# A change to a kernel

A Trainium2 kernel in raw Bass. Each change is traced through the code before it is run; then its result is given, and at the end why.

## The inputs

From the reference program:

~~~python
D_MODEL = 1024
BATCH = 1
SEQ = 256
DEPTH = 2
N_A_LAYERS = DEPTH // 2
N_B_LAYERS = DEPTH - N_A_LAYERS
POOL_WINDOWS = (2, 4, 8, 16)
N_POOL_GROUPS = len(POOL_WINDOWS)
POOL_GROUP = D_MODEL // N_POOL_GROUPS
HEAD_DIM = 64
N_HEADS = D_MODEL // HEAD_DIM
MOBA_BLOCK = 256
MOBA_TOPK = 3
Q_BLOCK = 128
NUM_BUCKETS = 32
MAX_DISTANCE = 128
D_FF = -(-8 * D_MODEL // (3 * 256)) * 256
EPS = 1e-6
N_MIXERS = 4
N_HEADS_GROUP = D_MODEL // (N_MIXERS * HEAD_DIM)
GROUP_WIDTH = N_HEADS_GROUP * HEAD_DIM
MIX_WIDTH = N_MIXERS * GROUP_WIDTH
Q_BLK = 128
GRID_W = 64
NA_ROWS = 8
NA_COLS = 16
DIFF_QK_DIM = HEAD_DIM // 2
DIL_PATTERNS = ((128, 1), (512, 4), (2048, 16))
MLA_Q_RANK = D_MODEL // 4
MLA_KV_RANK = D_MODEL // 8
MLA_NOPE = HEAD_DIM
MLA_ROPE = HEAD_DIM // 2
MLA_V = HEAD_DIM
ROPE_THETA = 10000.0
T5_BUCKETS = 32
T5_MAX_DIST = 1024
T5_HEADS = 2 * N_HEADS_GROUP
D_FF_2 = ((8 * D_MODEL + 3 * 256 - 1) // (3 * 256)) * 256
_drawn_inputs = setup_inputs
def setup_inputs(seed=0):
    out = dict(first_inputs(seed))
    for name, value in second_inputs(seed + 1).items():
        if name != "x":
            out[name + "_2"] = value
    return out
def setup_inputs(seed=0):
    import zlib
    import numpy as np
    out = dict(_drawn_inputs(seed))
    spreads = {}
    factors = {'kv_norm': 2.668, 'na_rpb_2': 4.45, 'mla_q_norm_2': 8.0, 'mla_kv_norm_2': 6.864}
    for name, (base, spread) in spreads.items():
        noise = np.random.default_rng([zlib.crc32(name.encode()), seed]).standard_normal(out[name].shape)
        drawn = base * np.exp(spread * noise) if base else spread * noise
        out[name] = __import__('jax').numpy.asarray(drawn.astype(out[name].dtype))
    for name, factor in factors.items():
        out[name] = (out[name] * factor).astype(out[name].dtype)
    return out
~~~

## The kernel

This version passes the check below. Parts that the changes do not touch are left out, as marked.

~~~python
import math
from contextlib import ExitStack
import numpy as np
import concourse.bass as bass
from concourse import mybir
F32 = mybir.dt.float32
F32R = mybir.dt.float32r
ALU = mybir.AluOpType
ACT = mybir.ActivationFunctionType
AX_X = mybir.AxisListType.X
P = 128
T = 256
D = 1024
TT = T // P
KC = D // P
HALF = 512
DFF = 2816
FB = 256
NB = DFF // FB
# ... lines 20 to 31 left out
POOL_U = 0
FFN_U = [1, 50, 98, 146]
# ... lines 34 to 49 left out
def shape_constants():
# ... lines 51 to 76 left out
    first = np.clip(c - 8, 0, 48)[:, None]
# ... lines 78 to 86 left out
def moba_script():
    def unit(n):
        return [("unit", n), ("split", n + 2), ("proj", n)]
# ... lines 90 to 93 left out
        return [("S", i) for i in x] + [("N", i) for i in x]
    def TH(*x):
        return [("T", i) for i in x]
    for g in range(4):
        i = 4 * g
# ... lines 99 to 105 stand in the diff
    def unit(n):
        return [("unit", n), ("split", n + 2), ("proj", n)]
    def S(*x):
        return [("S", i) for i in x]
    def N(*x):
# ... lines 111 to 113 left out
    def V(*x):
        return [("V", i) for i in x]
    s += unit(0) + unit(1) + unit(2) + [("mla_T",)] + unit(3) + [("mla_B",), ("mla_G",)] + unit(4)
    s += S(0, 1) + N(0, 1) + unit(5)
    s += TH(0, 1) + S(2, 3) + N(2, 3) + unit(6)
    s += TH(2, 3) + S(4, 5) + N(4, 5) + V(0, 1, 2, 3) + [("O", 0)] + S(6, 7) + N(6, 7) + unit(7)
    s += TH(4, 5) + S(8, 9) + N(8, 9) + TH(6, 7) + V(4, 5) + S(10, 11) + N(10, 11) + unit(8)
    s += TH(8, 9) + S(12, 13) + N(12, 13) + V(6, 7) + [("O", 1)] + V(8, 9) + S(14, 15) + N(14, 15) + unit(9)
# ... lines 122 to 128 stand in the diff
    with ctx:
        def sb(name, shape, dt=F32):
            return ctx.enter_context(nc.sbuf_tensor(name, shape, dt))
        def sem(name):
            return ctx.enter_context(nc.semaphore(name))
        raw = sb("raw", [P, SLOTS, UNIT])
# ... lines 135 to 140 left out
        h_hi, h_lo = h_both[:, :, 0, :], h_both[:, :, 1, :]
        o_hi = sb("o_hi", [P, KC, T], F32R)
        o_lo = sb("o_lo", [P, KC, T], F32R)
# ... lines 144 to 148 left out
        pr = sb("pr", [P, 8, 2, T])
        pt = sb("pt", [P, 4, 2 * T])
        ident = sb("ident", [P, P])
# ... lines 152 to 184 left out
        gate32 = pr[:, 4, :, :]
        up32 = pr[:, 5, :, :]
# ... lines 187 to 197 left out
        banks = ctx.enter_context(nc.psum_tensor("bank", [P, 8, HALF], F32))
        bank = [banks[:, i, :] for i in range(8)]
        ACC = [4, 5, 6, 7]
        vec_dram = nc.dram_tensor("vec_scratch", [24, SEQ_D], F32, kind="Internal")
        rpb_dram = nc.dram_tensor("rpb_scratch", [120, P], F32, kind="Internal")
        raw_in = [sem(f"raw_in{i}") for i in range(SLOTS)]
        hi_ready, lo_ready, units_used = sem("hi_ready"), sem("lo_ready"), sem("units_used")
        x_in = sem("x_in")
        small_in, scale_in, pool_scaled = sem("small_in"), sem("scale_in"), sem("pool_scaled")
        table_in, onehot_in = sem("table_in"), sem("onehot_in")
        layer_in = [sem("layer_in0"), sem("layer_in1")]
        gains_in = [sem("gains_in0"), sem("gains_in1")]
        band_in = sem("band_in")
        scratch_out, bias_in, bias2_in, na_in = sem("scratch_out"), sem("bias_in"), sem("bias2_in"), sem("na_in")
        na_ready = sem("na_ready")
        consts_set, pad_set, vec_done, vec_out = sem("consts_set"), sem("pad_set"), sem("vec_done"), sem("vec_out")
        x_ready, squares, msq_ready, rstd_ready = sem("x_ready"), sem("squares"), sem("msq_ready"), sem("rstd_ready")
        xn_ready, xT_ready, hT_hi, hT_lo = sem("xn_ready"), sem("xT_ready"), sem("hT_hi"), sem("hT_lo")
        acc_ready = sem("acc_ready")
        scaled_ready = sem("scaled_ready")
# ... lines 218 to 223 stand in the diff
        out_hi, out_lo = sem("out_hi"), sem("out_lo")
        mla_sq, mla_ms, mla_rs, mla_lat, mla_t, mla_tT = (sem("mla_sq"), sem("mla_ms"), sem("mla_rs"),
                                                          sem("mla_lat"), sem("mla_t"), sem("mla_tT"))
        kv_sum, kv_mean, kv_rsqrt, kv_bcast, kv_lat = sem("kv_sum"), sem("kv_mean"), sem("kv_rsqrt"), sem("kv_bcast"), sem("kv_lat")
        mla_g, mla_rope, mla_qk, mla_copied = sem("mla_g"), sem("mla_rope"), sem("mla_qk"), sem("mla_copied")
        d_sq, d_red, d_ms, d_rs, d_n = sem("d_sq"), sem("d_red"), sem("d_ms"), sem("d_rs"), sem("d_n")
        lam_r, lam_x, lam_done, vchain = sem("lam_r"), sem("lam_x"), sem("lam_done"), sem("vchain")
        pool_d, rpb_in, ones_set = sem("pool_d"), sem("rpb_in"), sem("ones_set")
        fin, stored = sem("fin"), sem("stored")
        NORM_X = {0: 0, 1: 1, 2: 2, 3: 2, 4: 3, 5: 4, 6: 5, 7: 6, 8: 7, 9: 8, 10: 9}
        XN_NO = {0: 0, 1: 1, 2: 2, 3: 3, 4: 4, 6: 5, 7: 6, 8: 7, 9: 8}
        HT_NO = {0: 0, 1: 1, 2: 2, 3: 3, 4: 4, 6: 5, 7: 6, 8: 7, 9: 8}
# ... lines 236 to 247 left out
        OUT_LO = [[4, 5, 6, 7], [8, 9, 10, 11]]
# ... lines 249 to 255 left out
        for l in range(2):
            i0, q0, _ = stage_items(l)
            nt = 0
            for ev in mix_script():
                if ev[0] == "T":
                    first = item_of_head(ev[1])
# ... lines 262 to 290 left out
        MIX_OUT_CHUNK = [6, 0, 2, 4]
# ... lines 292 to 308 left out
        def _(sp):
            def load(src, n, b=0, slot=None):
                if not (isinstance(n, int) and n < SLOTS and isinstance(b, int)):
                    sp.wait_ge(lo_ready, n - 2 + 3 * b)
                s = slot_of(n)
                dst = raw[:, s, :]
                if tuple(src.shape)[1:] == (KC, 160):
                    dst = raw[:, s, 0:KC * 160]
                dst = dst.rearrange("p (k n) -> p k n", k=src.shape[1])
# ... lines 318 to 402 left out
            def load_na(l, r):
                for h in range(4):
                    off = ((l * 4 + h) * 15 + 4 + r) * P
# ... lines 406 to 412 left out
            for l in range(2):
                for n in range(15):
# ... lines 415 to 421 left out
                    if n == 5 and l == 0:
                        for i, dst in ((0, bias_diff), (1, bias_dil)):
                            sp.dma_start(dst, bass.AP(vec_dram, (16 + 4 * i) * SEQ_D, [[1, P], [SEQ_D, 4], [1, 384]])).then_inc(bias2_in, 16)
# ... lines 425 to 443 left out
        def _(pool):
# ... lines 445 to 454 left out
            def mask_na(l):
# ... lines 456 to 458 left out
                for q in range(2):
                    for h in range(4):
                        v = bias_na[:, q, h, :].rearrange("p (a b) -> p a b", a=4)
                        pool.tensor_tensor(v, v, nmask[:, :].unsqueeze(1).broadcast_to([P, 4, 64]), ALU.add).then_inc(na_ready, 1)
# ... lines 463 to 482 left out
        def _(act):
            def split(n, b=0):
                s = slot_of(n)
                if n == POOL_U:
                    act.wait_ge(pool_scaled, 1)
                else:
                    act.wait_ge(raw_in[s], 16 * (n // SLOTS + 1 + b))
                if not (isinstance(b, int) and n + 3 * b < SLOTS):
                    act.wait_ge(units_used, n - 2 + 3 * b)
                if n in (MIX_U[0] + 1, MIX_U[1] + 1):
                    for dst, src in kr_parts(whi[:, s, :], raw[:, s, :]):
                        i = act.activation(dst, src, ACT.Copy)
                    i.then_inc(hi_ready, 1)
                else:
                    act.activation(whi[:, s, :], raw[:, s, :], ACT.Copy).then_inc(hi_ready, 1)
# ... lines 498 to 505 left out
                act.activation(junk[:, :], x[:, t, h * HALF:(h + 1) * HALF], ACT.Square, scale=1.0 / 32,
                               accum_out=ssq[:, t, h:h + 1]).then_inc(squares, 1)
            def h_out(j, t, h):
                dst = o_hi if j == 3 else h_hi
# ... lines 510 to 550 stand in the diff
                n = u0 + 3 * (NB - 1)
                split(n + 1)
                split(n + 2)
                silu(NB - 1)
                if n + 3 < N_UNITS:
                    split(n + 3)
            def proj_copy(no, n, dst, bk, scale=1.0):
                act.wait_ge(units_used, n + 1)
                act.activation(dst, bk, ACT.Copy, scale=scale).then_inc(proj_out, 1)
# ... lines 560 to 568 left out
            def pt_copy(q, head, width):
# ... lines 570 to 572 left out
                act.activation(pt[:, head % 4, 0:width], bank[2 + q % 2][:, 0:width], ACT.Copy).then_inc(pt_ready, 1)
            def o_copy(no, nheads, bk, chunk):
                act.wait_ge(pv_done, nheads)
                act.activation(o_hi[:, chunk:chunk + 2, :], bank[bk][:, :].rearrange("p (c k) -> p c k", c=2),
                               ACT.Copy).then_inc(out_hi, 1)
# ... lines 578 to 580 left out
            for i, nr in enumerate((16, 4, 4)):
                act.wait_ge(vec_done, i + 1)
                act.activation(vecs[0:nr, i, 0:SEQ_D], bank[4 + i][0:nr, :], ACT.Copy).then_inc(vec_out, 1)
            for k in range(4):
# ... lines 585 to 588 left out
                act.activation(h_hi[:, 2 * k:2 * k + 2, :], bank[k][:, :].rearrange("p (c k) -> p c k", c=2),
                               ACT.Copy).then_inc(hT_hi, 1)
            split(2)
            ffn(0)
            for ev in moba_script():
# ... lines 594 to 600 left out
                elif k == "proj" and ev[1] < 12:
# ... lines 602 to 604 left out
                    if n < 2:
                        dst = kg[:, 0] if n else vg[:, 0]
# ... lines 607 to 625 left out
            def mix(l):
# ... lines 627 to 659 left out
                for ev in mix_script():
# ... lines 661 to 663 left out
                    elif k == "proj":
# ... lines 665 to 677 left out
                        elif n < 11:
                            g, kind = (n - 2) // 3, (n - 2) % 3
                            par = (g + 1) % 2
                            dst = (kg, qg, vg)[kind][:, par].rearrange("p a b -> p (a b)")
# ... lines 682 to 730 left out
        def _(dve):
# ... lines 732 to 736 left out
            def split(n, b=0):
                s = slot_of(n)
                dve.wait_ge(hi_ready, n + 1 + 3 * b)
                if n in (MIX_U[0] + 1, MIX_U[1] + 1):
                    parts = zip(kr_parts(wlo[:, s, :], raw[:, s, :]), kr_parts(whi[:, s, :], raw[:, s, :]))
                    for (dst, src), (hi, _) in parts:
                        i = dve.tensor_tensor(dst, src, hi.bitcast(F32), ALU.subtract)
                    i.then_inc(lo_ready, 1)
                else:
                    dve.tensor_tensor(wlo[:, s, :], raw[:, s, :], whi[:, s, :].bitcast(F32), ALU.subtract).then_inc(lo_ready, 1)
            def add_residual(version, t, h):
                if (t, h) == (1, 1):
                    dve.wait_ge(units_used, LAST_U[version] + 1)
                else:
                    dve.wait_ge(acc_ready, 3 * ACC_NO[version] + 2 * t + h + 1)
                xs = x[:, t, h * HALF:(h + 1) * HALF]
                acc = bank[ACC[2 * t + h]][:, :]
                dve.tensor_tensor(xs, xs, acc, ALU.add).then_inc(x_ready, 1)
            def mean_square(version, t):
                dve.wait_ge(squares, part_no(version, t, 1) + 1)
                if version:
                    dve.wait_ge(rstd_ready, tile_no(version - 1, t) + 1)
                dve.tensor_scalar(msq[:, t:t + 1], ssq[:, t, 0:1], ssq[:, t, 1:2], EPS, ALU.add, ALU.add).then_inc(msq_ready, 1)
            def normalise(j, t, h):
                if (t, h) == (0, 0):
                    dve.wait_ge(gains_in[j % 2], 16 * (j // 2 + 1))
                dve.wait_ge(rstd_ready, tile_no(NORM_X[j], t) + 1)
                if j in XN_NO and XN_NO[j] > 1:
                    dve.wait_ge(xT_ready, 4 * (HT_NO[j] - 2) + 2 * t + 2)
                cols = slice(h * HALF, (h + 1) * HALF)
                dst = x if j == 5 else xn
                done = x_ready if j == 5 else fin if j == 10 else xn_ready
                dve.scalar_tensor_tensor(out=dst[:, t, cols], in0=x[:, t, cols], scalar=rstd[:, t:t + 1],
                                         in1=gains[:, j % 2, cols], op0=ALU.mult, op1=ALU.mult).then_inc(done, 1)
            def h_lo_out(j, t, h):
                dst, hi = (o_lo, o_hi) if j == 3 else (h_lo, h_hi)
                dve.wait_ge(hT_hi, 4 * HT_NO[j] + 2 * t + h + 1)
                cols = (slice(None), slice(4 * h, 4 * h + 4), slice(t * P, (t + 1) * P))
                dve.tensor_tensor(dst[cols], bank[2 * t + h][:, :].rearrange("p (c k) -> p c k", c=4),
                                  hi[cols].bitcast(F32), ALU.subtract).then_inc(hT_lo, 1)
            def norm(j):
                v = NORM_X[j]
                add_residual(v, 0, 0)
                add_residual(v, 0, 1)
                mean_square(v, 0)
                if v in AFTER_FFN:
                    normalise(j, 0, 0)
                    normalise(j, 0, 1)
                    add_residual(v, 1, 0)
                    h_lo_out(j, 0, 0)
                    add_residual(v, 1, 1)
                    h_lo_out(j, 0, 1)
                    mean_square(v, 1)
                else:
                    add_residual(v, 1, 0)
                    add_residual(v, 1, 1)
                    normalise(j, 0, 0)
                    mean_square(v, 1)
                    normalise(j, 0, 1)
                normalise(j, 1, 0)
                normalise(j, 1, 1)
                for t in range(1 if v in AFTER_FFN else 0, TT):
                    for h in range(2):
                        h_lo_out(j, t, h)
            def split_half(n, part):
                s = slot_of(n)
                cols = slice(part * UNIT // 2, (part + 1) * UNIT // 2)
                if part == 0:
                    dve.wait_ge(hi_ready, n + 1)
                i = dve.tensor_tensor(wlo[:, s, cols], raw[:, s, cols], whi[:, s, cols].bitcast(F32), ALU.subtract)
                if part:
                    i.then_inc(lo_ready, 1)
# ... lines 809 to 825 left out
            def lambdas():
# ... lines 827 to 832 left out
                for l in range(2):
                    init = 0.8 - 0.6 * math.exp(-0.3 * l)
                    dve.wait_ge(lam_x, l + 1)
                    dve.tensor_scalar(neglam[:, l:l + 1], lam_e[:, l, 1:2], lam_e[:, l, 0:1], -init, ALU.subtract, ALU.add)
# ... lines 837 to 866 stand in the diff
                    lo = o_lo[:, 2 * par:2 * par + 2, :].rearrange("p a b -> p (a b)")
                    if not isinstance(b, int) or b >= 2:
                        dve.wait_ge(units_used, u0 - 1 + 3 * b)
                    dve.tensor_copy(hi, act32).then_inc(act_hi, 1)
                    dve.wait_ge(act_hi, e0 + b + 1)
                    dve.tensor_tensor(lo, act32, hi.bitcast(F32), ALU.subtract).then_inc(act_ready, 1)
                def last_glu():
                    b = NB - 1
                    up3, sil3, act3 = pr[:, 5, :, :], pr[:, 0, :, :], pr[:, 1, :, :]
                    dve.wait_ge(units_used, u0 + 1 + 3 * b)
                    dve.wait_ge(glu_ready, e0 + b)
                    dve.wait_ge(silu_ready, e0 + b + 1)
                    dve.wait_ge(act_ready, e0 + b)
                    for t in range(TT):
                        tok = slice(t * P, (t + 1) * P)
                        i = dve.tensor_reduce(up3[:, :, tok], halves(2)[:, :, tok, :], AX_X, ALU.add)
                        if t == 0:
                            then_wait(i)
                            then_wait(dve.tensor_tensor(act3[:, :, tok], sil3[:, :, tok], up3[:, :, tok], ALU.mult))
# ... lines 886 to 892 stand in the diff
                            dve.wait_ge(act_hi, e0 + b + 1)
# ... lines 894 to 903 stand in the diff
                    split(u0 + 2, b)
# ... lines 905 to 911 stand in the diff
                n = u0 + 3 * (NB - 1)
                split(n + 1)
                sum_gate(NB - 1)
                split(n + 2)
# ... lines 916 to 932 left out
            def normal(i, width0=T, lam=None):
# ... lines 934 to 941 left out
                else:
                    then_wait(dve.tensor_scalar(rsum[:, s, :], rsum[:, s, :], lam, None, ALU.mult))
# ... lines 944 to 948 left out
            def o_low(no, bk, chunk):
                dve.wait_ge(out_hi, no + 1)
                dve.tensor_tensor(o_lo[:, chunk:chunk + 2, :], bank[bk][:, :].rearrange("p (c k) -> p c k", c=2),
                                  o_hi[:, chunk:chunk + 2, :].bitcast(F32), ALU.subtract).then_inc(out_lo, 1)
# ... lines 953 to 963 left out
            dve.tensor_tensor(w, w, scale, ALU.mult).then_inc(pool_scaled, 1)
            for k in range(4):
                if k == 1:
                    split(0)
                dve.wait_ge(hT_hi, k + 1)
                dve.tensor_tensor(h_lo[:, 2 * k:2 * k + 2, :], bank[k][:, :].rearrange("p (c k) -> p c k", c=2),
                                  h_hi[:, 2 * k:2 * k + 2, :].bitcast(F32), ALU.subtract).then_inc(hT_lo, 1)
# ... lines 971 to 1047 left out
            def mix(l):
# ... lines 1049 to 1055 left out
                for ev in mix_script():
# ... lines 1057 to 1079 left out
                    elif k == "mla_B":
                        dve.wait_ge(kv_bcast, l + 1)
                        then_wait(dve.tensor_copy(latT[:, 2, :], bank[3][:, 0:T]))
                        dve.scalar_tensor_tensor(out=latT[:, 2, :], in0=bank[5][:, 0:T], scalar=mlag[:, l, 2:3], in1=latT[:, 2, :],
                                                 op0=ALU.mult, op1=ALU.mult).then_inc(kv_lat, 1)
# ... lines 1085 to 1117 left out
                    elif k == "diff_stats":
                        dve.wait_ge(d_sq, l + 1)
                        dve.tensor_reduce(dsq[:, :], dsquare.rearrange("p (g n) -> p g n", n=HD), AX_X, ALU.add).then_inc(d_red, 1)
                        dve.wait_ge(d_red, l + 1)
                        dve.tensor_scalar(dms[:, :], dsq[:, :], EPS, None, ALU.add).then_inc(d_ms, 1)
                    elif k == "diff_norm":
                        dve.wait_ge(d_rs, l + 1)
                        dve.tensor_tensor(dno.rearrange("p (g n) -> p g n", n=HD), bank[6][:, :].rearrange("p (g n) -> p g n", n=HD),
                                          drs[:, :].unsqueeze(2).broadcast_to([P, 8, HD]), ALU.mult).then_inc(d_n, 1)
                    elif k == "diff_T":
                        q = q0 + T_DIFF
                        dve.wait_ge(pt_ready, q + 1)
                        dve.scalar_tensor_tensor(out=o_lo[:, 2:4, :].rearrange("p a b -> p (a b)"), in0=bank[2 + q % 2][:, :],
                                                 scalar=subln_s[:, l:l + 1],
                                                 in1=o_hi[:, 2:4, :].bitcast(F32).rearrange("p a b -> p (a b)"),
                                                 op0=ALU.mult, op1=ALU.subtract).then_inc(out_lo, 1)
# ... lines 1134 to 1147 left out
        def _(pe):
# ... lines 1149 to 1152 left out
            def w8(n, width=FB):
                s = slot_of(n)
                return tuple(w[:, s, 0:KC * width].rearrange("p (k n) -> p k n", k=KC) for w in (whi, wlo))
# ... lines 1156 to 1158 left out
            def feature_major(n, bk, toks, j, src):
                hi, lo = w8(n)
# ... lines 1161 to 1165 left out
            def both_halves(n, bk, jjs=range(2)):
                hi, lo = w8(n)
                for jj in jjs:
                    for kc in range(KC):
                        pe.matmul(bank[bk + jj][:, :], hi[:, kc, jj * P:(jj + 1) * P],
                                  h_both[:, kc, :, :].rearrange("p a t -> p (a t)"), start=(kc == 0), stop=False)
                for jj in jjs:
                    for kc in range(KC):
# ... lines 1174 to 1191 stand in the diff
                for kc in range(KC):
                    if kc % 4 == 0:
                        pe.wait_ge(hT_hi, 4 * HT_NO[j] + 3 + kc // 4)
                    for w in (hi, lo):
                        pe.matmul(bank[bk][:, 0:T], w[:, kc, 0:P], src[0][:, kc, :], start=(kc == 0 and w is hi), stop=False)
# ... lines 1197 to 1200 left out
            def first_token_major(n, bk, t, j):
                hi, lo = w8(n)
                pe.wait_ge(lo_ready, n + 1)
                dst = bank[bk][:, t * FB:(t + 1) * FB]
                for kc in range(KC):
                    if kc % 4 == 0:
                        pe.wait_ge(hT_hi, 4 * HT_NO[j] + 2 * t + kc // 4 + 1)
                    pe.matmul(dst, h_hi[:, kc, t * P:(t + 1) * P], hi[:, kc, :], start=(kc == 0), stop=False)
                    pe.matmul(dst, h_hi[:, kc, t * P:(t + 1) * P], lo[:, kc, :], start=False, stop=False)
                wait_h(j, t)
# ... lines 1211 to 1216 stand in the diff
                    mm = three(bank[bk][:, col:col + width], src[0][:, kc, t * P:(t + 1) * P], src[1][:, kc, t * P:(t + 1) * P],
                               hi[:, kc, wcols], lo[:, kc, wcols], kc == 0, kc == KC - 1)
                return mm
            def residual(n, chunks, src, first, last, tiles=range(TT), before_last=None):
                hi, lo = w2(n)
                for t in tiles:
                    for h in range(2):
                        if before_last is not None and h:
                            transposes(before_last, 0)
                        for k in range(2):
                            mm = three(bank[ACC[2 * t + h]][:, :], src[0][:, chunks + k, t * P:(t + 1) * P],
                                       src[1][:, chunks + k, t * P:(t + 1) * P], hi[:, k, h * HALF:(h + 1) * HALF],
                                       lo[:, k, h * HALF:(h + 1) * HALF], first and k == 0, last and k == 1)
                        if last and (t, h) != (1, 1):
                            mm.then_inc(acc_ready, 1)
                return mm
            def used(bump):
                bump.then_inc(units_used, 1)
            def transposes(j, t):
                for h in range(2):
                    pe.wait_ge(xn_ready, 4 * XN_NO[j] + 2 * t + h + 1)
                    if HT_NO[j] == 3:
                        pe.wait_ge(hT_lo, 4 * 2 + 2 * t + h + 1)
                    for k in range(4):
                        mm = pe.transpose(bank[2 * t + h][:, k * P:(k + 1) * P],
                                          xn[:, t, (4 * h + k) * P:(4 * h + k + 1) * P], ident[:, :])
                    mm.then_inc(xT_ready, 1)
            H = (h_hi, h_lo)
            O = (o_hi, o_lo)
# ... lines 1246 to 1248 left out
            def wait_h(j, t):
                pe.wait_ge(hT_lo, 4 * HT_NO[j] + 2 * t + 2)
# ... lines 1251 to 1264 left out
            pe.wait_ge(lo_ready, 1)
            pe.wait_ge(vec_out, 3)
            hi, lo = w8(POOL_U)
            for t in range(TT):
                for h in range(2):
                    for g in (2 * h, 2 * h + 1):
                        pe.wait_ge(hT_lo, g + 1)
                        for k in range(2):
                            mm = three(bank[ACC[2 * t + h]][:, (g % 2) * 256:(g % 2) * 256 + 256],
                                       h_hi[:, 2 * g + k, tile(t)], h_lo[:, 2 * g + k, tile(t)],
                                       hi[:, 2 * g + k, :], lo[:, 2 * g + k, :], k == 0, k == 1)
                    if (t, h) != (1, 1):
                        mm.then_inc(acc_ready, 1)
            used(mm)
# ... lines 1279 to 1297 stand in the diff
                    used_slot = (u0 + 1) if not last else (u0 + 3 * NB - 1)
                    return residual(used_slot, 2 * par, O, first, last)
                gate_up(1, 1)
                used(down(0, 0, u0 + 4, first=True))
                with pe.Fori(2, NB - 1, 2) as b:
# ... lines 1303 to 1308 left out
                for t in range(TT):
                    if t == 0:
                        pe.wait_ge(act_ready, e0 + b)
                    pe.wait_ge(lo_ready, u0 + 2 + 3 * b + t)
# ... lines 1313 to 1315 left out
                    if t == 0:
                        pe.wait_ge(act_tile0, f + 1)
                        pe.wait_ge(lo_ready, u0 + 3 + 3 * b)
                    else:
                        pe.wait_ge(act_ready, e0 + b + 1)
# ... lines 1321 to 1349 left out
                else:
                    mm = pe.matmul(bank[bk][rows, c0:c0 + T], v[:, 1, h * HD:(h + 1) * HD], p[:, T:2 * T], start=False, stop=True)
                mm.then_inc(pv_done, 1)
            for ev in moba_script():
                k = ev[0]
# ... lines 1355 to 1361 stand in the diff
                        used(first_token_major(u, 4, 1, 2))
                    elif n == 1:
                        feature_major(u, 5, ALL, 0, H)
                        for t in range(TT):
                            transposes(3, t)
# ... lines 1367 to 1370 left out
                    elif n < 12:
                        pe.wait_ge(proj_out, n - 1)
                        for x2 in range(2):
                            if n < 6:
                                mm = feature_major(u, 4 + n % 2, ALL, x2, O)
                            elif n % 2 == 0:
                                mm = feature_major(u, 4 + n % 2, ALL, x2, H)
# ... lines 1378 to 1389 stand in the diff
                    rows = slice((h % 2) * HD, (h % 2) * HD + HD)
                    pe.wait_ge(proj_out, 5 + 2 * g)
                    scores_of(i, qall[rows, 2 * g + h // 2, :], kg[rows, g % 2, h // 2, :], True)
                elif k == "T":
                    pe.wait_ge(normed, ev[1] + 1)
                    transpose_head(ev[1], ev[1], True)
                elif k == "V":
                    i = ev[1]
                    g = i // 4
                    if i % 4 == 0:
                        pe.wait_ge(proj_out, 6 + 2 * g)
                        if g == 2:
                            pe.wait_ge(out_lo, 1)
# ... lines 1403 to 1406 left out
            def mix(l):
# ... lines 1408 to 1414 left out
                t_of = {}
                for ev in mix_script():
                    k = ev[0]
                    if k == "unit":
# ... lines 1419 to 1425 stand in the diff
                        if n == 1:
                            hi, lo = w8(u, 192)
                            for kc in range(KC):
                                three(bank[bk][:, 0:T], hi[:, kc, 0:P], lo[:, kc, 0:P],
# ... lines 1430 to 1438 left out
                        elif n < 11 and (n - 2) % 3 == 2:
                            for t in range(TT):
                                mm = token_major(u, bk, t * FB, FB, t, H, slice(0, FB))
                            used(mm)
                        elif n < 11:
# ... lines 1444 to 1458 stand in the diff
                        for t in range(TT):
                            mm = pe.matmul(bank[1][:, t:t + 1], kv_sq[:, tile(t)], ones[:, :], start=True, stop=True)
                        mm.then_inc(kv_sum, 1)
                        pe.wait_ge(mla_lat, l + 1)
# ... lines 1463 to 1509 left out
                    elif k == "T":
# ... lines 1511 to 1513 left out
                        if nt == T_DIFF + 2:
                            pe.wait_ge(out_lo, OUT_LO[l][2] + 1)
# ... lines 1516 to 1518 left out
                    elif k == "V":
# ... lines 1520 to 1522 left out
                        if h % 4 == 0:
                            if g:
                                pe.wait_ge(proj_out, p0 + 3 * (g - 1) + 3)
                            if g == 2:
                                pe.wait_ge(out_lo, OUT_LO[l][0] + 1)
# ... lines 1528 to 1578 left out
~~~

## The check

Each version is built for the chip and then run in the instruction-level simulator with its race detector on. The run must end, and the outputs must be finite and agree with the reference within bounds. A version can fail by a data race, a semaphore race, a deadlock, NaN or inf, wrong values, a read of memory that it has not written, or a refusal by the build. The simulator fills memory that was never written with NaN and refuses most reads of bytes that still belong to an earlier tile.

## Change 1, to the kernel above

~~~diff
--- before.py
+++ after.py
@@ -99,7 +99,7 @@
         s += S(i, i + 1) + unit(6 + 2 * g)
         s += TH(i, i + 1) + S(i + 2, i + 3) + unit(7 + 2 * g)
         s += TH(i + 2, i + 3) + [("V", i + h) for h in range(4)] + [("O", g)]
-    s += unit(14) + [("unit", 15), ("split", 17)]
+    s += unit(14) + [("unit", 15)]
     return s
 def mix_script():
     s = []
@@ -122,7 +122,7 @@
     s += TH(10, 11) + V(10, 11) + [("diff_stats",)] + S(16, 17) + N(16, 17) + [("diff_norm",)] + unit(10)
     s += [("diff_T",)] + S(18, 19) + N(18, 19) + TH(12) + unit(11)
     s += TH(13, 14) + V(12, 13) + TH(15) + unit(12)
-    s += V(14, 15) + [("O", 3)] + unit(13) + [("unit", 14), ("split", 16)]
+    s += V(14, 15) + [("O", 3)] + unit(13) + [("unit", 14)]
     return s
 def bass_two_stacks(nc, a, c, out):
     ctx = ExitStack()
@@ -218,6 +218,7 @@
         gate_sum, up_sum = sem("gate_sum"), sem("up_sum")
         silu_ready, glu_ready, act_hi, act_ready = sem("silu_ready"), sem("glu_ready"), sem("act_hi"), sem("act_ready")
         act_tile0 = sem("act_tile0")
+        gate_up_tile0, act_transposed = sem("gate_up_tile0"), sem("act_transposed")
         proj_out = sem("proj_out")
         scores, maxed, exped, summed, normed = sem("scores"), sem("maxed"), sem("exped"), sem("summed"), sem("normed")
         transposed, pt_ready, pv_done = sem("transposed"), sem("pt_ready"), sem("pv_done")
@@ -510,41 +511,60 @@
                 act.wait_ge(xT_ready, 4 * (HT_NO[j] - 1) + 2 * t + h + 1)
                 act.activation(dst[:, 4 * h:4 * h + 4, t * P:(t + 1) * P],
                                bank[2 * t + h][:, :].rearrange("p (c k) -> p c k", c=4), ACT.Copy).then_inc(hT_hi, 1)
-            def norm(j, square_too=True, late_split=None):
+            def norm(j, square_too=True, late_split=None, by_tile=False):
+                by_tile = by_tile or late_split is not None
                 for t in range(TT):
                     for h in range(2):
                         if square_too:
                             square(NORM_X[j], t, h)
-                    if t == 0 and late_split is not None:
-                        split(late_split)
+                    if t == 0 and by_tile:
+                        if late_split is not None:
+                            split(late_split)
                         for h in range(2):
                             h_out(j, 0, h)
-                for t in range(0 if late_split is None else 1, TT):
+                for t in range(1 if by_tile else 0, TT):
                     for h in range(2):
                         h_out(j, t, h)
             def ffn(f):
-                u0, e0 = FFN_U[f], NB * f
-                norm([1, 4, 7, 9][f])
+                u0, e0, g0 = FFN_U[f], NB * f, (NB - 1) * f
+                norm([1, 4, 7, 9][f], late_split=u0 + 1 if f else None, by_tile=True)
                 if f == 0:
                     for l in range(2):
                         act.wait_ge(lam_r, 2 * l + 2)
                         act.activation(lam_e[:, l, :], lam_s[:, l, :], ACT.Exp).then_inc(lam_x, 1)
+                def first_silu(t):
+                    if t == 0:
+                        act.wait_ge(gate_up_tile0, f + 1)
+                        if f == 0:
+                            act.wait_ge(scratch_out, 64)
+                        else:
+                            act.wait_ge(glu_ready, e0)
+                    else:
+                        act.wait_ge(units_used, u0 + 2)
+                    i = act.activation(pr[:, 0, t, :], bank[ACC[t]][:, 0:FB], ACT.Silu)
+                    if t:
+                        i.then_inc(silu_ready, 1)
+                def first_act_hi():
+                    act.wait_ge(act_transposed, f + 1)
+                    act.activation(o_hi[:, 0:2, :], bank[ACC[2]][:, :].rearrange("p (c k) -> p c k", c=2), ACT.Copy).then_inc(act_hi, 1)
                 def silu(b):
-                    act.wait_ge(gate_sum, e0 + b + 1)
-                    if not (isinstance(b, int) and e0 + b == 0):
-                        act.wait_ge(glu_ready, e0 + b)
-                    else:
-                        act.wait_ge(scratch_out, 64)
+                    act.wait_ge(gate_sum, g0 + b)
+                    act.wait_ge(glu_ready, e0 + b)
                     act.activation(sil, gate32.rearrange("p a b -> p (a b)"), ACT.Silu).then_inc(silu_ready, 1)
+                first_silu(0)
                 split(u0 + 2)
-                silu(0)
                 split(u0 + 3)
+                first_silu(1)
                 def block_steps(b):
                     split(u0 + 1, b)
                     split(u0 + 2, b)
                     silu(b)
                     split(u0 + 3, b)
-                block_steps(1)
+                split(u0 + 1, 1)
+                first_act_hi()
+                split(u0 + 2, 1)
+                silu(1)
+                split(u0 + 3, 1)
                 with act.Fori(2, NB - 1, 2) as b:
                     block_steps(b)
                     block_steps(b + 1)
@@ -837,30 +857,52 @@
                     dve.tensor_scalar(subln_s[:, l:l + 1], subln[:, l:l + 1], 1.0 - init, None, ALU.mult).then_inc(lam_done, 1)
                 dve.wait_ge(lam_done, 2)
             def ffn(f):
-                u0, e0 = FFN_U[f], NB * f
-                norm([1, 4, 7, 9][f])
+                u0, e0, g0 = FFN_U[f], NB * f, (NB - 1) * f
+                j = [1, 4, 7, 9][f]
+                add_residual(NORM_X[j], 0, 0)
+                add_residual(NORM_X[j], 0, 1)
+                mean_square(NORM_X[j], 0)
+                if f == 0:
+                    add_residual(NORM_X[j], 1, 0)
+                normalise(j, 0, 0)
+                normalise(j, 0, 1)
+                if f:
+                    add_residual(NORM_X[j], 1, 0)
+                h_lo_out(j, 0, 0)
+                add_residual(NORM_X[j], 1, 1)
+                h_lo_out(j, 0, 1)
+                mean_square(NORM_X[j], 1)
                 split(u0 + 1)
+                normalise(j, 1, 0)
+                normalise(j, 1, 1)
+                h_lo_out(j, 1, 0)
+                h_lo_out(j, 1, 1)
                 if f == 0:
                     lambdas()
+                def first_glu():
+                    for t in range(TT):
+                        if t == 0:
+                            dve.wait_ge(silu_ready, e0 + 1)
+                        i = dve.tensor_tensor(pr[:, 1, t, :], pr[:, 0, t, :], bank[ACC[t]][:, FB:2 * FB], ALU.mult)
+                    i.then_inc(glu_ready, 1)
+                def first_act_lo():
+                    dve.wait_ge(act_hi, e0 + 1)
+                    dve.tensor_tensor(o_lo[:, 0:2, :], bank[ACC[2]][:, :].rearrange("p (c k) -> p c k", c=2),
+                                      o_hi[:, 0:2, :].bitcast(F32), ALU.subtract).then_inc(act_ready, 1)
                 def halves(bk):
                     return banks[:, bk:bk + 2, :].rearrange("p j (a t) -> p j t a", a=2)
                 def sum_gate(b):
-                    first = isinstance(b, int) and b == 0
-                    dve.wait_ge(units_used, u0 + 1 if first else u0 + 3 * b)
-                    if not (first and e0 == 0):
-                        dve.wait_ge(silu_ready, e0 + b)
-                    dve.tensor_reduce(gate32, halves(ACC[0] if first else 0), AX_X, ALU.add).then_inc(gate_sum, 1)
+                    dve.wait_ge(units_used, u0 + 3 * b)
+                    dve.wait_ge(silu_ready, e0 + b)
+                    dve.tensor_reduce(gate32, halves(0), AX_X, ALU.add).then_inc(gate_sum, 1)
                 def sum_up(b):
-                    first = isinstance(b, int) and b == 0
-                    dve.wait_ge(units_used, u0 + 2 if first else u0 + 1 + 3 * b)
-                    if not (first and e0 == 0):
-                        dve.wait_ge(glu_ready, e0 + b)
-                    dve.tensor_reduce(up32, halves(ACC[2] if first else 2), AX_X, ALU.add).then_inc(up_sum, 1)
+                    dve.wait_ge(units_used, u0 + 1 + 3 * b)
+                    dve.wait_ge(glu_ready, e0 + b)
+                    dve.tensor_reduce(up32, halves(2), AX_X, ALU.add).then_inc(up_sum, 1)
                 def glu(b, par):
                     dve.wait_ge(silu_ready, e0 + b + 1)
-                    dve.wait_ge(up_sum, e0 + b + 1)
-                    if not (isinstance(b, int) and e0 + b == 0):
-                        dve.wait_ge(act_ready, e0 + b)
+                    dve.wait_ge(up_sum, g0 + b)
+                    dve.wait_ge(act_ready, e0 + b)
                     dve.tensor_tensor(act32, sil, up32.rearrange("p a b -> p (a b)"), ALU.mult).then_inc(glu_ready, 1)
                     dve.wait_ge(glu_ready, e0 + b + 1)
                     hi = o_hi[:, 2 * par:2 * par + 2, :].rearrange("p a b -> p (a b)")
@@ -886,7 +928,7 @@
                             then_wait(dve.tensor_copy(o_hi[:, 0:2, tok], act3[:, :, tok]))
                         else:
                             i.then_inc(up_sum, 1)
-                            dve.wait_ge(up_sum, e0 + b + 1)
+                            dve.wait_ge(up_sum, g0 + b)
                             dve.tensor_tensor(act3[:, :, tok], sil3[:, :, tok], up3[:, :, tok], ALU.mult).then_inc(glu_ready, 1)
                             dve.wait_ge(glu_ready, e0 + b + 1)
                             dve.tensor_copy(o_hi[:, 0:2, tok], act3[:, :, tok]).then_inc(act_hi, 1)
@@ -894,10 +936,8 @@
                         dve.tensor_tensor(o_lo[:, 0:2, tok], act3[:, :, tok], o_hi[:, 0:2, tok].bitcast(F32),
                                           ALU.subtract).then_inc(act_ready if t else act_tile0, 1)
                 split(u0 + 2)
-                sum_gate(0)
                 split(u0 + 3)
-                sum_up(0)
-                glu(0, 0)
+                first_glu()
                 def block_steps(b, par):
                     split(u0 + 1, b)
                     sum_gate(b)
@@ -905,7 +945,13 @@
                     sum_up(b)
                     glu(b, par)
                     split(u0 + 3, b)
-                block_steps(1, 1)
+                split(u0 + 1, 1)
+                first_act_lo()
+                sum_gate(1)
+                split(u0 + 2, 1)
+                sum_up(1)
+                glu(1, 1)
+                split(u0 + 3, 1)
                 with dve.Fori(2, NB - 1, 2) as b:
                     block_steps(b, 0)
                     block_steps(b + 1, 1)
@@ -1174,18 +1220,6 @@
                         mm = pe.matmul(bank[bk + jj][:, T:2 * T], lo[:, kc, jj * P:(jj + 1) * P], h_hi[:, kc, :],
                                        start=False, stop=(kc == KC - 1))
                 return mm
-            def first_both_halves(n, bk, j):
-                hi, lo = w8(n)
-                pe.wait_ge(lo_ready, n + 1)
-                for kc in range(KC):
-                    if kc % 4 == 0:
-                        pe.wait_ge(hT_hi, 4 * HT_NO[j] + 3 + kc // 4)
-                    pe.matmul(bank[bk][:, 0:T], hi[:, kc, 0:P], h_hi[:, kc, :], start=(kc == 0), stop=False)
-                    pe.matmul(bank[bk][:, T:2 * T], lo[:, kc, 0:P], h_hi[:, kc, :], start=False, stop=False)
-                wait_h(j, 1)
-                for kc in range(KC):
-                    pe.matmul(bank[bk][:, T:2 * T], hi[:, kc, 0:P], h_lo[:, kc, :], start=False, stop=(kc == KC - 1))
-                return both_halves(n, bk, (1,))
             def first_feature_major(n, bk, src, j):
                 hi, lo = w8(n)
                 pe.wait_ge(lo_ready, n + 1)
@@ -1211,6 +1245,40 @@
                 for kc in range(KC):
                     mm = pe.matmul(dst, h_lo[:, kc, t * P:(t + 1) * P], hi[:, kc, :], start=False, stop=(kc == KC - 1))
                 return mm
+            def tile_product(n, dst, t, j, late_lo=False):
+                hi, lo = w8(n)
+                if late_lo:
+                    pe.wait_ge(hi_ready, n + 1)
+                    wait_h(j, t)
+                else:
+                    pe.wait_ge(lo_ready, n + 1)
+                for kc in range(KC):
+                    if kc % 4 == 0 and not late_lo:
+                        pe.wait_ge(hT_hi, 4 * HT_NO[j] + 2 * t + kc // 4 + 1)
+                    pe.matmul(dst, h_hi[:, kc, t * P:(t + 1) * P], hi[:, kc, :], start=(kc == 0), stop=False)
+                    if late_lo:
+                        pe.matmul(dst, h_lo[:, kc, t * P:(t + 1) * P], hi[:, kc, :], start=False, stop=False)
+                    else:
+                        pe.matmul(dst, h_hi[:, kc, t * P:(t + 1) * P], lo[:, kc, :], start=False, stop=False)
+                if late_lo:
+                    pe.wait_ge(lo_ready, n + 1)
+                else:
+                    wait_h(j, t)
+                for kc in range(KC):
+                    if late_lo:
+                        mm = pe.matmul(dst, h_hi[:, kc, t * P:(t + 1) * P], lo[:, kc, :], start=False, stop=(kc == KC - 1))
+                    else:
+                        mm = pe.matmul(dst, h_lo[:, kc, t * P:(t + 1) * P], hi[:, kc, :], start=False, stop=(kc == KC - 1))
+                return mm
+            def last_two_by_tile(n, chunks, ready, j):
+                for t in range(TT):
+                    for i in range(2):
+                        if t == 0:
+                            pe.wait_ge(lo_ready, n + i + 1)
+                            pe.wait_ge(out_lo, ready[i])
+                        mm = residual(n + i, chunks[i], O, False, i == 1, (t,), j if t and i else None)
+                        if t:
+                            used(mm)
             def token_major(n, bk, col, width, t, src, wcols, total=FB):
                 hi, lo = w8(n, total)
                 for kc in range(KC):
@@ -1279,19 +1347,36 @@
             def ffn(f):
                 u0, e0 = FFN_U[f], NB * f
                 j = [1, 4, 7, 9][f]
+                g0 = (NB - 1) * f
                 if f == 0:
                     pe.wait_ge(small_in, 15 * 16)
+                    transposes(j, 0)
                 for t in range(TT):
-                    transposes(j, t)
-                used(first_both_halves(u0, ACC[0], j))
-                pe.wait_ge(lo_ready, u0 + 2)
-                used(both_halves(u0 + 1, ACC[2]))
+                    if t:
+                        transposes(j, 1)
+                    mm = tile_product(u0, bank[ACC[t]][:, 0:FB], t, j)
+                    if t:
+                        used(mm)
+                    mm = tile_product(u0 + 1, bank[ACC[t]][:, FB:2 * FB], t, j, True)
+                    if t:
+                        used(mm)
+                    else:
+                        mm.then_inc(gate_up_tile0, 1)
+                def first_act_transposes():
+                    pe.wait_ge(glu_ready, e0 + 1)
+                    for jj in range(2):
+                        for t in range(TT):
+                            mm = pe.transpose(bank[ACC[2]][:, jj * T + t * P:jj * T + (t + 1) * P],
+                                              pr[:, 1, t, jj * P:(jj + 1) * P], ident[:, :])
+                    mm.then_inc(act_transposed, 1)
                 def gate_up(b, off):
                     for u, summed in enumerate((gate_sum, up_sum)):
                         pe.wait_ge(lo_ready, u0 + 3 * b + u)
                         if off >= 2:
-                            pe.wait_ge(summed, e0 + b)
+                            pe.wait_ge(summed, g0 + b - 1)
                         used(both_halves(u0 - 1 + u, 2 * u))
+                        if off == 1 and u == 0:
+                            first_act_transposes()
                 def down(b, par, k, first=False, last=False):
                     pe.wait_ge(act_ready, e0 + b + 1)
                     pe.wait_ge(lo_ready, k + 1)
@@ -1355,7 +1440,8 @@
                 if k == "unit":
                     n = ev[1]
                     u = MOBA_U + n
-                    pe.wait_ge(lo_ready, u + 1)
+                    if n < 14:
+                        pe.wait_ge(lo_ready, u + 1)
                     if n == 0:
                         first_token_major(u, 4, 0, 2)
                         transposes(2, 1)
@@ -1378,12 +1464,14 @@
                             else:
                                 mm = token_major(u, 4 + n % 2, x2 * FB, FB, x2, H, slice(0, FB))
                         used(mm)
-                    else:
+                    elif n < 14:
                         if n == 12:
                             pe.wait_ge(proj_out, 12)
                         pe.wait_ge(out_lo, 3 if n == 12 else n - 11)
-                        mm = residual(u, 2 * (n - 12), O, n == 12, n == 15)
+                        mm = residual(u, 2 * (n - 12), O, n == 12, False)
                         used(mm)
+                    elif n == 15:
+                        last_two_by_tile(u - 1, (4, 6), (3, 4), 4)
                 elif k == "S":
                     i = ev[1]
                     g, h = i // 4, i % 4
@@ -1419,7 +1507,7 @@
                         n = ev[1]
                         u = u0 + n
                         bk = mix_bank(n)
-                        if n:
+                        if 1 <= n < 13:
                             pe.wait_ge(lo_ready, u + 1)
                         if 4 <= n < 11:
                             pe.wait_ge(proj_out, p0 + n - 3)
@@ -1444,15 +1532,17 @@
                             for x2 in range(2):
                                 mm = feature_major(u, bk, ALL, x2, H)
                             used(mm)
-                        else:
+                        elif n < 13:
                             if n == 11:
                                 pe.wait_ge(proj_out, p0 + 9)
                                 pe.wait_ge(d_n, l + 1)
                                 pe.wait_ge(out_lo, OUT_LO[l][1] + 1)
                             else:
-                                pe.wait_ge(out_lo, OUT_LO[l][n - 11] + 1)
-                            mm = residual(u, MIX_OUT_CHUNK[n - 11], O, n == 11, n == 14)
+                                pe.wait_ge(out_lo, OUT_LO[l][1] + 1)
+                            mm = residual(u, MIX_OUT_CHUNK[n - 11], O, n == 11, False)
                             used(mm)
+                        elif n == 14:
+                            last_two_by_tile(u - 1, MIX_OUT_CHUNK[2:4], [OUT_LO[l][i] + 1 for i in (2, 3)], 7 + 2 * l)
                     elif k == "mla_T":
                         pe.wait_ge(mla_sq, 3 * l + 3)
                         pe.wait_ge(consts_set, 2)
~~~

### Trace

1. Hunks in diff order.
- `moba_script`, `mix_script`: the trailing `("split", 17)` and `("split", 16)` go.
- Semaphores `gate_up_tile0` and `act_transposed` are added.
- ACT: `norm` gains `by_tile`. `ffn` gains `first_silu` (banks 4 and 5 to `pr[:, 0]`) and `first_act_hi` (bank 6 to `o_hi`). `silu` now counts from `g0`.
- DVE: the norm is inlined and reordered. `first_glu` and `first_act_lo` replace block 0 of `sum_gate`, `sum_up` and `glu`. `gate_sum` and `up_sum` count from `g0`.
- PE: `first_both_halves` is replaced by `tile_product`. `last_two_by_tile` and `first_act_transposes` are new. The unit 14/15 (moba) and 13/14 (mix) residuals are regrouped.

2. Removed splits. FFN_U[1] = 50 makes unit 17 of moba number 51 = u0+1. ACT now runs it as `late_split=u0 + 1 if f else None`; for f = 0 the retained `split(2)` before `ffn(0)` is u0+1. DVE already had `split(u0 + 1)` inside `ffn`. Its script handler is left out. Each engine therefore shows one split of that unit.

3. Does the late split deadlock with the last residual? ACT's `split(u0+1)` waits `units_used >= u0-1`, which is unit u0-2 done. In `last_two_by_tile` that increment comes at t=1, i=0. PE then does t=1, i=1, h=0, and only then `transposes(before_last, 0)`, which waits for xn tile 0. DVE makes xn from acc_ready 1 and 2 (t=0, i=1) and from squares (0,0) and (0,1), which ACT issues before the split. No cycle. ACT's `h_out(j,0,*)` follows the transposes. DVE's `add_residual(1,1)` waits `units_used` LAST+1, posted after h=1 of the last unit; PE needs nothing more from DVE to reach it.

4. Counts there: acc_ready gets (0,0), (0,1), (1,0) with i=1, three as before. units_used gets two at t=1. Unit 14 gives no increment until then; the script's intervening `split(16)` needs `MOBA_U+14`, units 0 to 13, all posted. In mix, `split(15)` needs units through 12, also posted. Chunks (4, 6), out_lo (3, 4) and OUT_LO indices 2 and 3 match the removed expressions. Mix n = 12 keeps index 1.

5. Banks during that overlap. DVE reads 4 and 5 while PE writes 6 and 7, then 0 and 1. Earlier readers of 0 and 1 on DVE precede `xn_ready` in queue order, and ACT's precede its squares. DVE now writes xn tile 0 while PE is still in the residual, but that reads only `o_hi`, `o_lo`, `whi` and `wlo`. `h_hi` is overwritten only after PE's transposes, behind all projection matmuls; the Trainium skill (tensor engine page) states that matmuls complete in program order.

6. f = 0 start. PE does `transposes(1, 0)`; DVE adds (0,0), (0,1), (1,0) and normalises tile 0. ACT with `by_tile` does h_out for tile 0 before squares of tile 1. DVE's `h_lo_out(j,0,0)` waits hT_hi 5, given by that h_out. mean_square(1) then gets its squares. No cycle.

7. `tile_product` trips. t=0: gate to bank 4 cols 0:256, waiting lo_ready u0+1; up to cols 256:512, waiting hi_ready u0+2 and hT_lo 4·HT+2, later lo_ready u0+2. DVE's `split(u0+1)` precedes normalise tile 1 and does not need PE tile 1. Would the second `start` harm gate? The PSUM page says it clears bits, not data, and the gate group is finished by then. Bank 4's residual was read before xn tile 0, and bank 5's likewise. A 256-wide moving operand fits in a bank.

8. Late-half reads. With `late_lo` no `hT_hi` wait is present, but `wait_h` needs h_lo of this tile, and DVE waited hT_hi for each. t=1 uses hT_lo 4·HT+4. Closed.

9. First silu and glu. Tile 0 waits `gate_up_tile0` f+1, posted after both products. ACT and DVE on one bank at once? DVE waits `silu_ready` e0+1, posted only on tile 1's silu, after tile 0's on a FIFO queue, so the reads are apart. PE has finished both tiles by units_used u0+2. ACT's `split(u0+2)` needs u0 and `split(u0+3)` needs u0+1, both posted without silu(1). `pr[:, 0]` from attention: DVE reads precede xn, PE reads precede in order. For f = 0 `scratch_out` 64 still stands before the write.

10. Block 1. PE: gate of unit u0+2 into banks 0 and 1 after lo_ready u0+3; units_used u0+3; then `glu_ready` e0+1. DVE reaches `first_glu` after `split(u0+3)`, needing ACT's hi of u0+3, already available. PE transposes `pr[:, 1, t, jj*P:...]` to bank 6 at jj·256 + t·128: feature rows, chunk jj, token column, matching `"p (c k)"`. Bank 6's residual read by `add_residual(1,0)` precedes xn tile 1, which `transposes(j,1)` awaited. The transposes are fp32 with `ident`, four in one bank, nothing accumulating.

11. ACT: `split(u0+1,1)` needs units_used u0+2; `first_act_hi` needs act_transposed; `split(u0+2,1)` needs u0+3; `silu(1)` needs gate_sum g0+1. DVE: split, `first_act_lo` (act_hi e0+1), `sum_gate(1)` (u0+3, silu_ready e0+1). All satisfiable in that order. `glu(1,1)` rewrites `pr[:, 1]` only after act_ready e0+1, behind PE's transposes via act_hi. PE's `down(0)` overwrites banks 4 to 7 after act_ready e0+1, which follows all their readers.

12. Counter arithmetic, NB = 11. gate_sum and up_sum rise at b = 1..10, ten per ffn, so g0 = 10f. After block b the count is g0+b: `silu` and `glu` wait g0+b; PE for b=2 waits g0+1, for b=10 g0+9. `last_glu` increments to g0+10 and waits g0+b = g0+10. silu_ready, glu_ready, act_hi and act_ready still rise 11 per ffn. Lines 1303 to 1308 and 1313 to 1315 are left out; whether they name those sums cannot be seen.

13. Can act_hi be met by a wrong increment, now that ACT and DVE both raise it? DVE's next follows its wait on ACT's. ACT's next, in the following ffn, follows act_transposed, behind that stage's DVE work. They are ordered, so the waits are exact.

14. DVE's `lambdas()` comes after h_lo tile 1, and ACT's exp after h_out tile 1; neither holds the other. In the loop `g0 + b - 1` is a sum with a loop value and a constant, of the same affine kind as the others. Two added semaphores stay below the 256 on the core, of which some are reserved.

15. No fault follows from the printed lines. The riskiest access is PE's tile-0 transpose placed inside the last residual, with DVE overwriting xn there; it closes by `acc_ready` from t=0 and by ACT issuing squares before `split(late_split)`. The next riskiest, bank 6 reused for the transposes, closes by the act_hi and act_ready chain. The forecast is a pass, with the doubt in left-out handlers.

Verdict before the run: it passes the check (chance of passing: 84 in 100).

### Result

The version passed the check.

## Why change 1 passed

A near version failed with a data race:

~~~text
RaceCondition: Single-core race (core 0)
READ(raw) without proper synchronization with prior op WRITE(raw) that updates raw_in0 to 32, but this READ only waited on raw_in0 >= 16. The prior op is SDMA packets on HWDGE queue of SP (qSPDynamicHW) engines 0,1,2,3,4,5,6,7,8,9,10,11,12,13,14,15 (#34 on engine 0).
Prior Instruction I-90 :  SP DMACopy wait:S[lo_ready]>=1 out=[dt.float32@raw_set:[[6144, 128], [256, 8], [1, 256]]] in=[dt.float32@in_w_gate_up_set+256:[[5632, 128], [720896, 8], [1, 256]]] queue=qSPDynamicHW mode=Copy oob_is_err=True cce_op=AluOpType.bypass single_packet=False ant_dge_precooked=True  update:S[raw_in0]+=16
[cut]
~~~

From that version to this one:

~~~diff
--- before.py
+++ after.py
@@ -512,19 +512,21 @@
                 act.activation(dst[:, 4 * h:4 * h + 4, t * P:(t + 1) * P],
                                bank[2 * t + h][:, :].rearrange("p (c k) -> p c k", c=4), ACT.Copy).then_inc(hT_hi, 1)
-            def norm(j, square_too=True, late_split=None):
+            def norm(j, square_too=True, late_split=None, by_tile=False):
+                by_tile = by_tile or late_split is not None
                 for t in range(TT):
                     for h in range(2):
                         if square_too:
                             square(NORM_X[j], t, h)
-                    if t == 0 and late_split is not None:
-                        split(late_split)
+                    if t == 0 and by_tile:
+                        if late_split is not None:
+                            split(late_split)
                         for h in range(2):
                             h_out(j, 0, h)
-                for t in range(0 if late_split is None else 1, TT):
+                for t in range(1 if by_tile else 0, TT):
                     for h in range(2):
                         h_out(j, t, h)
             def ffn(f):
                 u0, e0, g0 = FFN_U[f], NB * f, (NB - 1) * f
-                norm([1, 4, 7, 9][f], late_split=u0 + 1)
+                norm([1, 4, 7, 9][f], late_split=u0 + 1 if f else None, by_tile=True)
                 if f == 0:
                     for l in range(2):
~~~

The easiest place to break is the count of splits of unit 2. `FFN_U` gives u0 = 1 for `ffn(0)`, and ACT already runs `split(2)` just before it. The passing line `late_split=u0 + 1 if f else None` keeps `norm` from splitting unit 2 again. `by_tile=True` still gives the tile-by-tile order.

The near version passed `late_split=u0 + 1` for every f, so ACT split unit 2 twice and raised `hi_ready` twice. DVE's `split(3)` waits `hi_ready` >= 4. The extra increment meets that wait before ACT's own `split(3)`, the one that waits for unit 3's load.

The message fits. I-90 waits `lo_ready` >= 1, which is n - 2 for n = 3. It reads `in_w_gate_up_set+256`, gate block 1, and raises `raw_in0` to 32. The read had only `raw_in0` >= 16 behind it. The message does not print the reader; DVE's `split(3)` is likely. `SLOTS` and `slot_of` are left out, but n = 3 with `raw_in0` at 32 fits three slots.

The rule comes from the code: DVE's split has no `raw_in` wait, so `hi_ready` must rise once per unit. For f >= 1 the late split stands in for the script's removed one, as with moba's unit 17, number 51.

The trace in hindsight. The forecast was right. Step 2 decided it: for f = 0 "the retained `split(2)` before `ffn(0)` is u0+1", so each engine shows one split of that unit. It did not say what a second split would do to `hi_ready`.

Step 14 is false in "neither holds the other". `lambdas()` has `dve.wait_ge(lam_x, l + 1)`, and ACT's Exp raises `lam_x` after its own wait on `lam_r`. So DVE does wait for ACT there, and the pass shows that order completes.

Step 2 left DVE's script handler open, and step 12 left open PE lines that might name `gate_sum` or `up_sum`. The pass settles both for the simulator; the chip is not run.

To carry over. When a split moves from a script into a shared routine, check every call of that routine for a unit already split elsewhere. Where another engine waits on a cumulative count such as `hi_ready`, one extra increment releases its read a unit early.
